# A change to a kernel

A Trainium2 kernel in Tile for eight cores. Each change is traced through the code before it is run; then its result is given, and at the end why.

## The inputs

From the reference program:

~~~python
D_MODEL = 1024
BATCH = 1
SEQ = 256
DEPTH = 1
HGRN_HEADS = 8
HGRN_DK = D_MODEL // HGRN_HEADS
HGRN_DV = D_MODEL // HGRN_HEADS
HGRN_CHUNK = 64
MOBA_HEADS = 8
MOBA_HD = D_MODEL // MOBA_HEADS
MOBA_BLOCK = 256
MOBA_TOPK = 3
MOBA_QCHUNK = 16
ROPE_THETA = 10000.0
D_FF = ((8 * D_MODEL + 3 * 256 - 1) // (3 * 256)) * 256
N_PROJ = 2 * HGRN_HEADS * HGRN_DK + 2 * HGRN_HEADS * HGRN_DV + 3 * MOBA_HEADS * MOBA_HD + 2 * D_MODEL
DN_ALPHA = (2.0 * DEPTH) ** 0.25
DN_BETA = (8.0 * DEPTH) ** -0.25
LN_EPS = 1e-5
RMS_EPS = 1e-6
kernel_name = 'hybrid_hgrn2_moba_deepnorm'
_drawn_inputs = setup_float32
def setup_float32(seed: int = 0) -> dict:
    key = jax.random.key(0)
    ks = jax.random.split(key, 16)
    def nrm(k, shape, scale):
        return jax.random.normal(k, shape, jnp.float32) * scale
    d_a = HGRN_HEADS * HGRN_DV
    d_b = MOBA_HEADS * MOBA_HD
    return {
        'x': nrm(ks[0], (BATCH, SEQ, D_MODEL), 1.0),
        'w_in': nrm(ks[1], (DEPTH, D_MODEL, N_PROJ), D_MODEL ** -0.5),
        'lb_logits': nrm(ks[2], (DEPTH + 1, HGRN_HEADS * HGRN_DK), 0.1),
        'hgrn_norm_w': 1.0 + nrm(ks[3], (DEPTH, d_a), 0.02),
        'w_branch_a': nrm(ks[4], (DEPTH, d_a, D_MODEL), d_a ** -0.5),
        'w_branch_b': nrm(ks[5], (DEPTH, d_b, D_MODEL), d_b ** -0.5),
        'b_gate': nrm(ks[6], (DEPTH, 2 * D_MODEL), 0.1),
        'w_out': nrm(ks[7], (DEPTH, D_MODEL, D_MODEL), D_MODEL ** -0.5 * DN_BETA),
        'ln1_w': 1.0 + nrm(ks[8], (DEPTH, D_MODEL), 0.02),
        'ln1_b': nrm(ks[9], (DEPTH, D_MODEL), 0.02),
        'w_ffn_in': nrm(ks[10], (DEPTH, D_MODEL, 2 * D_FF), D_MODEL ** -0.5),
        'w_ffn_down': nrm(ks[11], (DEPTH, D_FF, D_MODEL), D_FF ** -0.5 * DN_BETA),
        'ln2_w': 1.0 + nrm(ks[12], (DEPTH, D_MODEL), 0.02),
        'ln2_b': nrm(ks[13], (DEPTH, D_MODEL), 0.02),
    }
def setup_float32(seed=0):
    import zlib
    import numpy as np
    out = dict(_drawn_inputs(seed))
    spreads = {}
    factors = {'lb_logits': 8.0,
     'hgrn_norm_w': 24.97,
     'b_gate': 7.994,
     'ln1_w': 2.88,
     'ln1_b': 2.726,
     'ln2_w': 24.012,
     'ln2_b': 22.881,
     'w_branch_b': 3.19}
    for name, (base, spread) in spreads.items():
        noise = np.random.default_rng([zlib.crc32(name.encode()), seed]).standard_normal(out[name].shape)
        drawn = base * np.exp(spread * noise) if base else spread * noise
        out[name] = jnp.asarray(drawn.astype(out[name].dtype))
    for name, factor in factors.items():
        out[name] = (out[name] * factor).astype(out[name].dtype)
    return out
def setup_inputs():
    return {k: jnp.asarray(v).astype(jnp.bfloat16) for k, v in setup_float32(0).items()}
~~~

## The kernel

This version passes the check below.

~~~python
import numpy as np
import ml_dtypes
import concourse.bass as bass
import concourse.tile as tile
from concourse import mybir
from concourse.replica_groups import get_hbm_peer
BF = mybir.dt.bfloat16
F32 = mybir.dt.float32
A = mybir.AluOpType
AF = mybir.ActivationFunctionType
AX8 = ("core_a", "core_b", "hbm")
GROUP = [list(range(8))]
D = 1024
S = 256
NK = 8
FF = 2816
FC = FF // 8
ALPHA = 2.0 ** 0.25
LN_EPS = 1e-5
RMS_EPS = 1e-6
SCALE = 128 ** -0.5
LB_MIN = 5e-5
def input_shard_spec():
    return {
        "lb_logits": (None, AX8),
        "hgrn_norm_w": (None, AX8),
        "w_branch_a": (None, None, AX8),
        "w_branch_b": (None, None, AX8),
        "w_out": (None, None, AX8),
        "w_ffn_down": (None, AX8, None),
    }
def _rope_tables():
    half = 64
    inv = 10000.0 ** (-np.arange(half, dtype=np.float64) / half)
    ang = np.arange(S, dtype=np.float64)[None, :] * inv[:, None]
    c, s = np.cos(ang), np.sin(ang)
    t = np.concatenate([np.concatenate([c, c], 0), np.concatenate([-s, s], 0)], 1) * 128 ** -0.25
    return t.astype(ml_dtypes.bfloat16)
def _block_ones():
    i = np.arange(128) % 16
    return (i[:, None] == i[None, :]).astype(np.float32) / 1024
def kernel(tc: tile.TileContext, ins: dict, outs: list) -> None:
    nc = tc.nc
    V, SC, P, T, SY = nc.vector, nc.scalar, nc.gpsimd, nc.tensor, nc.sync
    out = outs[0]
    rope_d = nc.inline_tensor(_rope_tables(), name="rope_tab")
    bo_d = nc.inline_tensor(_block_ones(), name="blk_ones")
    with tc.sbuf_pool(name="sb", bufs=1) as sb, tc.psum_pool(name="ps", bufs=7) as pp, \
            tc.psum_pool(name="wp", bufs=1) as wpool:
        def tl(shape, dt, name):
            return sb.tile(shape, dt, name=name)
        def ps(name, dt=F32):
            n = 512 if dt == F32 else 1024
            return pp.tile([128, n], dt, name=name, tag="ps")
        xn = tl([128, 2, D], BF, "xn")
        xsrc = ins["x"][0].rearrange("(a p) d -> p a d", p=128)
        vrow = tl([19, 128], BF, "vrow")
        lrow = tl([2, 128], BF, "lrow")
        wz = tl([128, 512], BF, "wz")
        V.memset(wz[:], 0.0)
        rope = tl([128, 2, S], BF, "rope")
        SY.dma_start(out=rope[:], in_=rope_d[:, :].rearrange("p (c t) -> p c t", c=2))
        SY.dma_start(out=lrow[:], in_=ins["lb_logits"][:, :])
        for a in range(2):
            SC.dma_start(out=xn[:, a, :], in_=xsrc[:, a, :])
        pid = SY.partition_id()
        pid_p = P.partition_id()
        wr = ins["w_in"][0].rearrange("(k p) n -> p k n", p=128)
        G_HQ, G_HF, G_HI, G_HG, G_MQ, G_MK, G_MV, G_GA, G_GB = range(9)
        wt = {}
        pair, odd = (pid >> 1).with_bounds(max_val=3), pid & 1
        def load_group(g):
            t = tl([128, NK, 128], BF, f"w{g}")
            SY.dma_start(out=t[:], in_=wr[:, :, bass.ds(pid * 128 + g * 1024, 128)])
            wt[g] = t
        def load_pair(g0, g1):
            t = tl([128, NK, 256], BF, f"w{g0}")
            SY.dma_start(out=t[:], in_=wr[:, :, bass.ds(pair * 256 + odd * ((g1 - g0) * 1024) + g0 * 1024, 256)])
            wt[g0] = t
        def load_rows(r, v):
            SY.dma_start(out=vrow[r:r + v.shape[0], :], in_=v)
        def rows(nm):
            return ins[nm][0].rearrange("(r c) -> r c", c=128)
        load_group(G_HF)
        load_rows(0, rows("ln1_w"))
        load_pair(G_MQ, G_MK)
        load_rows(8, rows("ln1_b"))
        load_group(G_HQ)
        load_pair(G_HI, G_MV)
        load_rows(17, ins["b_gate"][0, bass.ds(pair * 256 + odd * 1024, 256)].rearrange("(a n) -> a n", a=2))
        load_rows(16, ins["hgrn_norm_w"][:, :])
        load_group(G_HG)
        wgate = tl([128, NK, 256], BF, "wgate")
        def load_gate(k0, k1):
            src = wr[:, k0:k1, bass.ds(pair * 256 + odd * 1024 + G_GA * 1024, 256)]
            SY.dma_start(out=wgate[:, k0:k1, :], in_=src)
        load_gate(0, 4)
        wb = {}
        def load_w(nm, gate):
            t = tl([128, NK, 128], BF, nm + "_t")
            if gate:
                gate(t[0:1, 0, 0:1])
            SY.dma_start(out=t[:], in_=ins[nm][0].rearrange("(p k) n -> p k n", k=NK))
            wb[nm] = t
        def v_gate(ap):
            V.memset(ap, 0.0)
        def s_gate(ap):
            SC.activation(ap, wz[0:1, 0:1], AF.Copy)
        wfi = tl([128, NK, 2, FC], BF, "wfi")
        wfd = tl([128, 3, D], BF, "wfd")
        bo = tl([128, 128], F32, "bo")
        lnv = tl([128, 4, 128], BF, "lnv")
        wfsrc = ins["w_ffn_in"][0].rearrange("(k p) n -> p k n", p=128)
        def load_wfi(k, n, eng=V):
            if eng is V:
                V.memset(wfi[0:1, k:k + n, 0, 0:1], 0.0)
            else:
                SC.activation(wfi[0:1, k:k + n, 0, 0:1], wz[0:1, 0:n].unsqueeze(2), AF.Copy)
            for i in range(k, k + n):
                SY.dma_start(out=wfi[:, i], in_=wfsrc[:, i, :].rearrange("p (j f) -> p j f", j=2)
                             [:, :, bass.ds(pid * FC, FC)])
        def load_wfi_half(k, j, gate):
            gate(wfi[0:1, k, j, 0:1])
            SY.dma_start(out=wfi[:, k, j, :], in_=wfsrc[:, k, j * FF:(j + 1) * FF][:, bass.ds(pid * FC, FC)])
        def load_wfd():
            V.memset(wfd[0:1, 0, 0:1], 0.0)
            SY.dma_start(out=wfd[:, 0:2, :], in_=ins["w_ffn_down"][0, 0:256].rearrange("(k p) n -> p k n", p=128))
            V.memset(wfd[0:1, 2, 0:1], 0.0)
            SY.dma_start(out=wfd[0:96, 2, :], in_=ins["w_ffn_down"][0, 256:352])
        def load_tail():
            V.memset(bo[0:1, 0:1], 0.0)
            SY.dma_start(out=bo[:], in_=bo_d[:, :])
            for i, nm in enumerate(("ln1_w", "ln1_b", "ln2_w", "ln2_b")):
                v = ins[nm][0].rearrange("(j c) -> j c", c=128)
                V.memset(lnv[0:1, i, 0:1], 0.0)
                SY.dma_start(out=lnv[:, i, :], in_=v.unsqueeze(1).broadcast_to([8, 16, 128]))
        ident = tl([128, 128], BF, "ident")
        P.memset(ident[:], 1.0)
        P.affine_select(out=ident[:], in_=ident[:], compare_op=A.is_equal, fill=0.0, base=0,
                        pattern=[[-1, 128]], channel_multiplier=1)
        mneg = tl([128, 128], BF, "mneg")
        P.memset(mneg[:], 0.0)
        P.affine_select(out=mneg[:], in_=mneg[:], compare_op=A.is_ge, fill=-30000.0, base=0,
                        pattern=[[-1, 128]], channel_multiplier=1)
        m01 = tl([128, 128], BF, "m01")
        P.memset(m01[:], 1.0)
        P.affine_select(out=m01[:], in_=m01[:], compare_op=A.is_ge, fill=0.0, base=0,
                        pattern=[[1, 128]], channel_multiplier=-1)
        zrow = wz[0:1, 0:128]
        kz, qz = [tl([128, 2, 8, 16], BF, n) for n in ("kz", "qz")]
        V.memset(kz[:, :, 4:8, :], 0.0)
        V.memset(qz[:, :, 0:4, :], 0.0)
        cst = tl([128, 8], F32, "cst")
        P.memset(cst[:, 0:1], 0.0)
        P.memset(cst[:, 1:2], LN_EPS)
        P.memset(cst[:, 2:3], -0.5)
        P.memset(cst[:, 3:4], RMS_EPS)
        P.memset(cst[:, 4:5], float(np.log(0.5)))
        xoa = tl([128, 2, 128], F32, "xoa")
        P.tensor_scalar(xoa[:], xn[:, :, bass.ds(pid_p * 128, 128)], ALPHA, None, A.mult)
        eps3 = tl([128, 3], F32, "eps3")
        P.memset(eps3[:], 0.0)
        P.memset(eps3[:, 1:2], LN_EPS * 128)
        H = range(2)
        yaA = [tl([128, NK, 128], BF, f"yaA{h}") for h in H]
        ybA = [tl([128, NK, 128], BF, f"ybA{h}") for h in H]
        gA = [tl([128, NK, 128], BF, f"gA{h}") for h in H]
        rA = [tl([128, NK, 128], BF, f"rA{h}") for h in H]
        stA = [tl([128, NK + 1, 3], F32, f"stA{h}") for h in H]
        for t in stA:
            P.memset(t[:, NK, :], 0.0)
            P.memset(t[:, NK, 1:2], D * LN_EPS)
        rO = [tl([128, 128], BF, f"rO{h}") for h in H]
        pA = [tl([128, NK, 128], BF, f"pA{h}") for h in H]
        oA = [tl([128, D], BF, f"oA{h}") for h in H]
        QK, HV = [tl([128, 2, S], BF, n) for n in ("QK", "HV")]
        GG = [tl([128, 2, 128], BF, f"GG{h}") for h in H]
        shared = [t[:] for l in ((QK, HV), GG, yaA, ybA, gA, rA, rO, pA, oA) for t in l] + [t[:, 0:NK, :] for t in stA]
        with tc.collective(replica_groups=GROUP, shared_outs=shared, sems=22) as cc:
            sems = list(cc.sems)
            def bcast(i, dst, src, **kw):
                inc = cc.remote_dma_broadcast_einops(dst, src, remote_sem=sems[i], local_sem=sems[20], **kw)
                cc.wait_inc(sems[20], nc.gpsimd.remote_dma_broadcast_local_sem_inc, acquire_for_writing=[src])
                cc.wait_inc(sems[i], inc, acquire=[dst])
            ET = mybir.EngineType
            def swap(i, dst, src):
                for arm in tc.SwitchCoreId([ET.Pool], n=128):
                    e = arm.logical % 2
                    peer = get_hbm_peer(arm.pa)
                    to = ((0x00ff, 1 - e, peer.peer_routing_id, peer.peer_pid),
                          (0xff00, e, arm.pa.rid, arm.pa.pnc))
                    cc.remote_dma_fused(
                        [bass.RemoteDMATransfer(
                            dma_engine_mask=m, srcs=[bass.Src(src[:, a, :])],
                            dsts=[bass.Dst(dst[:, e, :], rid=rid, pnc=pnc, write_sem=sems[i].sem)])
                            for m, a, rid, pnc in to], local_sem=sems[20])
                    cc.wait_inc(sems[20], 16, acquire_for_writing=[src[:]])
                cc.wait_inc(sems[i], 16, acquire=[dst[:]])
            man = tc.manual_schedule(engines={ET.PE, ET.Activation, ET.DVE, ET.Pool})
            man.__enter__()
            SC.preload_act_table_set("natural_log_exp_and_others")
            wps = wpool.tile([128, 512], F32, name="wps", tag="wp")
            def warm(n):
                for _ in range(n):
                    T.matmul(wps[:, 0:512], wz[:, 0:128], wz[:], start=True, stop=True)
            warm(6)
            xT = tl([128, NK, S], BF, "xT")
            for a in range(2):
                for q in range(2):
                    pt = ps(f"xt{a}{q}", BF)
                    for i in range(4):
                        k = 4 * q + i
                        T.transpose(pt[:, 128 * i:128 * (i + 1)], xn[:, a, 128 * k:128 * (k + 1)], ident[:])
                    dst = xT[:, 4 * q:4 * q + 4, 128 * a:128 * (a + 1)]
                    src = pt[:, 0:512].rearrange("p (k t) -> p k t", k=4)
                    if q == 0:
                        V.tensor_copy(dst, src)
                    else:
                        SC.activation(dst, src, AF.Copy)
            def projT(g, name, a=0):
                p = ps(name)
                for k in range(NK):
                    T.matmul(p[:, 0:S], wt[g][:, k, 128 * a:128 * (a + 1)], xT[:, k, :],
                             start=(k == 0), stop=(k == NK - 1))
                return p
            def projN(g, name, n=128):
                p = ps(name)
                for h in H:
                    for k in range(NK):
                        T.matmul(p[:, n * h:n * (h + 1)], xT[:, k, 128 * h:128 * (h + 1)], wt[g][:, k, :],
                                 start=(k == 0), stop=(k == NK - 1))
                return p
            pl = ps("pl", BF)
            T.transpose(pl[:, 0:2], lrow[:], ident[0:2, 0:2])
            lcol = tl([128, 2], F32, "lcol")
            V.tensor_copy(lcol[:], pl[:, 0:2])
            lt = tl([128, 8], F32, "lt")
            LD, LE, LP, LB, LBF, L1M = [slice(i, i + 1) for i in range(6)]
            V.tensor_tensor(lt[:, LD], lcol[:, 1:2], lcol[:, 0:1], A.subtract)
            V.tensor_scalar(lt[:, LD], lt[:, LD], 40.0, -40.0, A.min, A.max)
            SC.activation(lt[:, LE], lt[:, LD], AF.Exp)
            SC.activation(lt[:, LP], lt[:, LE], AF.Ln, bias=1.0)
            SC.activation(lt[:, LB], lt[:, LP], AF.Exp, scale=-1.0)
            p_hf = projT(G_HF, "p_hf")
            zc = tl([128, S], F32, "zc")
            V.tensor_scalar(zc[:], p_hf[:, 0:S], -40.0, None, A.max)
            V.tensor_scalar(lt[:, LBF], lt[:, LB], LB_MIN, None, A.max)
            V.tensor_tensor(lt[:, L1M], lt[:, LD], lt[:, LP], A.subtract)
            Ez = tl([128, S], F32, "Ez")
            SC.activation(Ez[:], zc[:], AF.Exp, scale=-1.0)
            l2 = tl([128, S], F32, "l2")
            SC.activation(l2[:], Ez[:], AF.Ln, scale=lt[:, LBF], bias=1.0)
            l1 = tl([128, S], F32, "l1")
            SC.activation(l1[:], Ez[:], AF.Ln, bias=1.0)
            SC.preload_act_table_set("exp_and_others")
            warm(3)
            p_qk0 = projT(G_MQ, "p_qk0", 0)
            p_qk = [p_qk0, [ps(f"p_qk1{u}") for u in H]]
            for u in H:
                for k in range(NK):
                    T.matmul(p_qk[1][u][:, 0:128], wt[G_MQ][:, k, 128:256], xT[:, k, 128 * u:128 * (u + 1)],
                             start=(k == 0), stop=(k == NK - 1))
            p_hq = projT(G_HQ, "p_hq")
            qkr = tl([128, 2, S], BF, "qkr")
            sw = tl([128, 2, S], BF, "sw")
            t0, t1 = [tl([128, 2, S], BF, f"qk_{i}") for i in range(2)]
            def qk_src(a, u):
                return (p_qk[0][:, 0:S], slice(0, S)) if a == 0 else \
                    (p_qk[1][u][:, 0:128], slice(128 * u, 128 * (u + 1)))
            def rope_swap(a, u=0):
                p, ts = qk_src(a, u)
                SC.activation(sw[64:128, a, ts], p[0:64], AF.Copy)
                SC.activation(sw[0:64, a, ts], p[64:128], AF.Copy)
            def rope_t0(a, u=0):
                p, ts = qk_src(a, u)
                V.tensor_tensor(t0[:, a, ts], p, rope[:, 0, ts], A.mult)
            def rope_t1(a):
                V.tensor_tensor(t1[:, a, :], sw[:, a, :], rope[:, 1, :], A.mult)
            def rope_add(a):
                V.tensor_tensor(qkr[:, a, :], t0[:, a, :], t1[:, a, :], A.add)
            rope_t0(0)
            G = tl([128, S], F32, "G")
            V.tensor_tensor_scan(G[:], l2[:], l1[:], 0.0, A.add, A.subtract)
            w1 = tl([128, S], F32, "w1")
            P.tensor_tensor(w1[:], zc[:], l1[:], A.add)
            Gv = G[:].rearrange("p (b s) -> p b s", s=16)
            aC = tl([128, S], F32, "aC")
            aCv = aC[:].rearrange("p (b s) -> p b s", s=16)
            rope_t0(1, 0)
            rope_t0(1, 1)
            V.tensor_tensor(aCv, Gv, Gv[:, :, 7:8].broadcast_to([128, 16, 16]), A.subtract)
            Mc = Gv[:, :, 7]
            ca = tl([128, 56], F32, "ca")
            M2 = Mc.rearrange("p (m u) -> p m u", u=2)
            M4 = Mc.rearrange("p (m u) -> p m u", u=4)
            M8 = Mc.rearrange("p (m u) -> p m u", u=8)
            c4 = lambda o: ca[:, o:o + 8].rearrange("p (m u) -> p m u", u=2)
            c8 = lambda o: ca[:, o:o + 8].rearrange("p (m u) -> p m u", u=4)
            kg = tl([128, S], F32, "kg")
            V.tensor_tensor(kg[:], w1[:], aC[:], A.add)
            P.tensor_tensor(ca[:, 0:8], M2[:, :, 1], M2[:, :, 0], A.subtract)
            P.tensor_tensor(c8(32), M8[:, :, 4:8], M8[:, :, 3:4].broadcast_to([128, 2, 4]), A.subtract)
            P.tensor_tensor(ca[:, 40:48], Mc[:, 7:8].broadcast_to([128, 8]), Mc[:, 0:8], A.subtract)
            P.tensor_tensor(ca[:, 48:56], Mc[:, 8:16], Mc[:, 7:8].broadcast_to([128, 8]), A.subtract)
            P.tensor_tensor(c4(8), M4[:, :, 1:2].broadcast_to([128, 4, 2]), M4[:, :, 0:2], A.subtract)
            P.tensor_tensor(c4(16), M4[:, :, 2:4], M4[:, :, 1:2].broadcast_to([128, 4, 2]), A.subtract)
            P.tensor_tensor(c8(24), M8[:, :, 3:4].broadcast_to([128, 2, 4]), M8[:, :, 0:4], A.subtract)
            rope_swap(0)
            rope_swap(1, 0)
            rope_swap(1, 1)
            cf = tl([128, 56], F32, "cf")
            SC.activation(cf[:], ca[:], AF.Exp)
            KC = tl([128, S], BF, "KC")
            SC.activation(KC[:], kg[:], AF.Exp, scale=-1.0, bias=lt[:, L1M])
            tq = tl([128, S], F32, "tq")
            SC.activation(tq[:], p_hq[:, 0:S], AF.Tanh, scale=0.5)
            eC = tl([128, S], BF, "eC")
            SC.activation(eC[:], aC[:], AF.Exp, bias=cst[:, 4:5])
            rope_t1(0)
            rope_add(0)
            rope_t1(1)
            V.memset(wgate[0:1, 4, 0:1], 0.0)
            load_gate(4, 8)
            rope_add(1)
            q1 = tl([128, S], BF, "q1")
            V.scalar_tensor_tensor(q1[:], tq[:], 1.0, p_hq[:, 0:S], A.add, A.mult)
            hvl = tl([128, 2, S], BF, "hvl")
            p_hv = [ps(f"p_hv{h}") for h in H]
            for h in H:
                for k in range(NK):
                    T.matmul(p_hv[h][:, 0:S], xT[:, k, 128 * h:128 * (h + 1)], wt[G_HI][:, k, :],
                             start=(k == 0), stop=(k == NK - 1))
            def hv_copy(h):
                src = p_hv[h][:, 0:S].rearrange("p (a c) -> p a c", a=2)
                SC.activation(hvl[:, :, 128 * h:128 * (h + 1)], src, AF.Copy)
            for h in H:
                hv_copy(h)
            QC = tl([128, S], BF, "QC")
            V.tensor_tensor(QC[:], q1[:], eC[:], A.mult)
            KB = tl([128, 8, 2, 16], BF, "KB")
            KC2 = KC[:].rearrange("p (m u s) -> p m u s", u=2, s=16)
            V.tensor_copy(KB[:, :, 1, :], KC2[:, :, 1, :])
            def lvl(src, b, first, off, name, eng=V, t=None):
                n = 128 // b
                u = b // 16
                t = t or tl([128, n, u, 16], BF, name)[:]
                sv = src[:].rearrange("p (m w u s) -> p m w u s", w=2, u=u, s=16)
                eng.tensor_tensor(t, sv[:, :, 0 if first else 1],
                                  cf[:, off:off + n * u].rearrange("p (m u) -> p m u", u=u)
                                  .unsqueeze(3).broadcast_to([128, n, u, 16]), A.mult)
                return t.rearrange("p m u s -> p (m u s)") if b != 64 else None
            swap(17, QK, qkr)
            qr, kr = QK[:, 0, :], QK[:, 1, :]
            lvl(KC, 64, True, 24, "K64", P, kz[:, :, 0:4, :])
            V.tensor_tensor(KB[:, :, 0, :], KC2[:, :, 0, :],
                            cf[:, 0:8].unsqueeze(2).broadcast_to([128, 8, 16]), A.mult)
            K32 = lvl(KC, 32, True, 8, "K32", P)
            Q32 = lvl(QC, 32, False, 16, "Q32")
            lvl(QC, 64, False, 32, "Q64", P, qz[:, :, 4:8, :])
            swap(18, HV, hvl)
            load_w("w_branch_b", s_gate)
            load_w("w_branch_a", s_gate)
            K128 = lvl(KC, 128, True, 40, "K128", P)
            Q128 = lvl(QC, 128, False, 48, "Q128", P)
            KBf = KB[:].rearrange("p m u s -> p m (u s)")
            hv, mv = [HV[:, j, :].rearrange("p (h c) -> p h c", h=2) for j in range(2)]
            def hgrn_scores(h, a_ps=None):
                a_ps = a_ps or ps(f"a{h}")
                ze = [t[:, h].rearrange("p u s -> p (u s)") for t in (kz, qz)]
                T.matmul(a_ps[:, 0:128], wz[:, 0:128], wz[:, 0:128], start=True, stop=False)
                for b in range(2):
                    o = 32 * (2 * h + b)
                    T.matmul(a_ps[64 * b:64 * b + 32, 64 * b + 32:64 * b + 64], K32[:, o:o + 32], Q32[:, o:o + 32],
                             start=False, stop=False)
                for b in range(4):
                    m = 4 * h + b
                    t0 = 128 * h + 32 * b
                    T.matmul(a_ps[32 * b:32 * b + 16, 32 * b:32 * b + 16], KC[:, t0:t0 + 16], QC[:, t0:t0 + 16],
                             start=False, stop=False)
                    T.matmul(a_ps[32 * b:32 * b + 32, 32 * b + 16:32 * b + 32], KBf[:, m, :],
                             QC[:, t0 + 16:t0 + 32], start=False, stop=False)
                T.matmul(a_ps[:, 0:128], *ze, start=False, stop=True)
                return a_ps
            def hgrn_mask(h, a_ps):
                aT = tl([128, 128], BF, f"aT{h}")
                V.tensor_tensor(aT[:], a_ps[:, 0:128], m01[:], A.mult)
                return aT
            def hgrn_eps(h):
                o_ps = ps(f"o{h}")
                V.memset(o_ps[:, 128:129], (RMS_EPS * 128) ** 0.5)
                return o_ps
            def hgrn_mm(h, o_ps, aT, aT2):
                if h:
                    T.matmul(o_ps[:, 0:128], aT2[:], hv[:, 0, :], start=True, stop=False)
                T.matmul(o_ps[:, 0:128], aT[:], hv[:, h, :], start=(h == 0), stop=True)
            def hgrn_sq(h, o_ps):
                st = tl([128, 4], F32, f"rst{h}")
                sq = tl([128, 129], BF, f"rsq{h}")
                SC.activation(sq[:], o_ps[:, 0:129], AF.Square, scale=2 * 128 ** -0.5, accum_out=st[:, 0:1])
                P.tensor_tensor(st[:, 1:2], st[:, 0:1], cst[:, 2:3], A.pow)
                return st
            def diag(col, name):
                t = tl([128, 128], BF, name)
                V.tensor_scalar(t[:], ident[:], col, None, A.mult)
                return t
            def hgrn_u(h, o_ps, hgs):
                u = tl([128, 128], BF, f"u{h}")
                V.tensor_tensor(u[:], o_ps[:, 0:128], hgs[:], A.mult)
                return u
            def hgrn_send(h, u, dg):
                yt = ps(f"yt{h}")
                T.matmul(yt[:, 0:128], u[:], dg[:], start=True, stop=True)
                yT = tl([128, 128], BF, f"yaT{h}")
                V.tensor_scalar(yT[:], yt[:, 0:128], vcol[:, 16:17], None, A.mult)
                bcast(2 * h + 1, yaA[h][:], yT[:], repeat="R (a k) t -> S (R a) k t", sizes=dict(k=8))
            def att_scores(h):
                n = 128 * (h + 1)
                s_ps = ps(f"s{h}")
                T.matmul(s_ps[:, 0:n], qr[:, 128 * h:128 * (h + 1)], kr[:, 0:n], start=True, stop=False)
                T.matmul(s_ps[:, n - 128:n], ident[:], mneg[:], start=False, stop=True)
                return s_ps
            def att_max(h, s_ps):
                sm = tl([128, 4], F32, f"sm{h}")
                V.reduce_max(sm[:, 0:1], s_ps[:, 0:128 * (h + 1)], axis=mybir.AxisListType.X, negate=True)
                return sm
            def att_exp(h, s_ps, sm):
                n = 128 * (h + 1)
                pr = tl([128, n], BF, f"pr{h}")
                SC.activation(pr[:], s_ps[:, 0:n], AF.Exp, bias=sm[:, 0:1], accum_out=sm[:, 2:3])
                return pr, sm
            def att_tr(h, pr, dg, pt=None):
                n = 128 * (h + 1)
                pt = pt or ps(f"pt{h}")
                for j in range(h + 1):
                    T.matmul(pt[:, 128 * j:128 * (j + 1)], pr[:, 128 * j:128 * (j + 1)], dg[:], start=True, stop=True)
                pT = tl([128, n], BF, f"pT{h}")
                V.tensor_copy(pT[:], pt[:, 0:n])
                return pT
            def att_diag(h, sm):
                V.reciprocal(sm[:, 3:4], sm[:, 2:3])
                return diag(sm[:, 3:4], f"dp{h}")
            y_ps = [None, None]
            def att_mm(h, pT):
                y_ps[h] = ps(f"yb{h}")
                for j in range(h + 1):
                    T.matmul(y_ps[h][:, 0:128], mv[:, j, :], pT[:, 128 * j:128 * (j + 1)],
                             start=(j == 0), stop=(j == h))
            def att_send(h):
                yT = tl([128, 128], BF, f"ybT{h}")
                V.tensor_copy(yT[:], y_ps[h][:, 0:128])
                bcast(2 * h, ybA[h][:], yT[:], repeat="R (a k) t -> S (R a) k t", sizes=dict(k=8))
            def merge_mm(h, j):
                w, y = ((wb["w_branch_a"], yaA[h]), (wb["w_branch_b"], ybA[h]))[j]
                z = ps(f"z{j}{h}")
                for k in range(NK):
                    T.matmul(z[:, 0:128], w[:, k, :], y[:, k, :], start=(k == 0), stop=(k == NK - 1))
                return z
            m_ = {}
            def merge_mul(h, j, z):
                m_[h, j] = tl([128, 128], BF, f"m{j}{h}")
                V.scalar_tensor_tensor(m_[h, j][:], GG[h][:, j, :], 1.0, z[:, 0:128], A.add, A.mult)
            def merge_send(h):
                g = tl([128, 128], BF, f"g{h}")
                V.tensor_tensor(g[:], m_[h, 0][:], m_[h, 1][:], A.add)
                bcast(4 + h, gA[h][:], g[:], repeat="R (a k) t -> S (R a) k t", sizes=dict(k=8))
            p_hg = [None, None]
            hgs = [tl([128, 128], F32, f"hgs{h}") for h in H]
            th = [tl([128, 128], F32, f"th{h}") for h in H]
            def hg_mm(h):
                p_hg[h] = ps(f"p_hg{h}")
                for k in range(NK):
                    T.matmul(p_hg[h][:, 0:128], xT[:, k, 128 * h:128 * (h + 1)], wt[G_HG][:, k, :],
                             start=(k == 0), stop=(k == NK - 1))
                SC.activation(th[h][:], p_hg[h][:, 0:128], AF.Tanh, scale=0.5)
                if h == 0:
                    load_wfi_half(7, 0, s_gate)
            def hg_mul(h):
                V.scalar_tensor_tensor(hgs[h][:], th[h][:], 1.0, p_hg[h][:, 0:128], A.add, A.mult)
            p_g = [wps, None]
            vgb = tl([128, 2], F32, "vgb")
            def gate_mm(h, a, k0, k1):
                dst = p_g[h][:, 128 * a:128 * (a + 1)]
                for k in range(k0, k1):
                    T.matmul(dst, wgate[:, k, 128 * a:128 * (a + 1)], xT[:, k, 128 * h:128 * (h + 1)],
                             start=(k == 0), stop=(k == NK - 1))
            ggl = [tl([128, 2, 128], BF, f"ggl{h}") for h in H]
            def gate_send(h):
                for a in range(2):
                    SC.activation(ggl[h][:, a, :], p_g[h][:, 128 * a:128 * (a + 1)], AF.Tanh, scale=0.5,
                                  bias=vgb[:, a:a + 1])
                    if (h, a) == (1, 0):
                        load_wfi(1, 2, SC)
            o0 = hgrn_eps(0)
            s0 = att_scores(0)
            s1 = att_scores(1)
            sm0 = att_max(0, s0)
            e0 = att_exp(0, s0, sm0)
            sm1 = att_max(1, s1)
            e1 = att_exp(1, s1, sm1)
            a0 = hgrn_scores(0)
            hg_mm(0)
            V.reciprocal(e0[1][:, 3:4], e0[1][:, 2:3])
            aT0 = hgrn_mask(0, a0)
            dp0 = diag(e0[1][:, 3:4], "dp0")
            a1 = ps("a1")
            pv = ps("pv", BF)
            hgrn_mm(0, o0, aT0, None)
            pT0 = att_tr(0, e0[0], dp0)
            rsq0 = hgrn_sq(0, o0)
            load_wfi(0, 1, SC)
            hg_mul(0)
            gate_mm(0, 0, 0, 4)
            att_mm(0, pT0)
            att_send(0)
            u0 = hgrn_u(0, o0, hgs[0])
            gate_mm(0, 0, 4, 8)
            T.transpose(pv[:, 0:19], vrow[:], ident[0:19, 0:19])
            vcol = tl([128, 17], F32, "vcol")
            SC.activation(vcol[:, 0:8], pv[:, 0:8], AF.Copy, scale=D ** 0.5)
            SC.activation(vcol[:, 8:17], pv[:, 8:17], AF.Copy)
            SC.activation(vgb[:], pv[:, 17:19], AF.Copy, scale=0.5)
            dg0 = diag(rsq0[:, 1:2], "dg0")
            dp1 = att_diag(1, e1[1])
            o1 = hgrn_eps(1)
            a2 = ps("a2")
            pt1 = ps("pt1")
            gate_mm(0, 1, 0, 4)
            hgrn_send(0, u0, dg0)
            gate_mm(0, 1, 4, 8)
            gate_send(0)
            load_w("w_out", s_gate)
            swap(19, GG[0], ggl[0])
            hgrn_scores(1, a1)
            T.matmul(a2[:, 0:128], K128, Q128, start=True, stop=True)
            aT2 = tl([128, 128], BF, "aT2")
            SC.activation(aT2[:], a2[:, 0:128], AF.Copy)
            aT1 = hgrn_mask(1, a1)
            pT1 = att_tr(1, e1[0], dp1, pt1)
            hg_mm(1)
            hgrn_mm(1, o1, aT1, aT2)
            rsq1 = hgrn_sq(1, o1)
            att_mm(1, pT1)
            att_send(1)
            hg_mul(1)
            load_wfi_half(7, 1, v_gate)
            u1 = hgrn_u(1, o1, hgs[1])
            zb, za = merge_mm(0, 1), merge_mm(0, 0)
            merge_mul(0, 1, zb)
            dg1 = diag(rsq1[:, 1:2], "dg1")
            merge_mul(0, 0, za)
            p_g[1] = wps
            gate_mm(1, 0, 0, 8)
            merge_send(0)
            hgrn_send(1, u1, dg1)
            gate_mm(1, 1, 0, 8)
            gate_send(1)
            SC.preload_act_table_set("silu_and_others")
            swap(21, GG[1], ggl[1])
            wo = wb["w_out"]
            rN = [tl([128, 128], BF, f"rN{h}") for h in H]
            def mix_mm(h):
                rn = ps(f"rn{h}")
                for k in range(NK):
                    T.matmul(rn[:, 0:128], gA[h][:, k, :], wo[:, k, :], start=(k == 0), stop=(k == NK - 1))
                return rn
            def mix(h, rn):
                st = tl([128, 3], F32, f"pst{h}")
                V.scalar_tensor_tensor(rN[h][:], rn[:, 0:128], 0.5, xoa[:, h, :], A.mult, A.add,
                                       accum_out=st[:, 0:1])
                return st
            def mix_sq(h, st):
                sq = tl([128, 128], BF, f"rnsq{h}")
                V.scalar_tensor_tensor(sq[:], rN[h][:], 1.0, rN[h][:], A.mult, A.mult, accum_out=st[:, 1:2])
                V.tensor_scalar(st[:, 2:3], st[:, 0:1], -1.0 / D, None, A.mult)
                bcast(8 + h, stA[h][:, 0:NK, :], st[:], repeat="R p f -> S p R f")
            def ln1_red(h):
                o = tl([128, 8], F32, f"ln1{h}")
                V.tensor_reduce(o[:, 0:3], stA[h][:].rearrange("p r f -> p f r"), axis=mybir.AxisListType.X, op=A.add)
                return o
            def ln1_stats(h, o):
                V.scalar_tensor_tensor(o[:, 3:4], o[:, 0:1], o[:, 2:3], o[:, 1:2], A.mult, A.add)
                P.tensor_tensor(o[:, 5:6], o[:, 3:4], cst[:, 2:3], A.pow)
                return o[:, 2:3], o[:, 5:6]
            def center(eng, dst, src, o):
                eng.tensor_scalar(dst, src, *o, A.add, A.mult)
            xh = [tl([128, 128], BF, f"xh{h}") for h in H]
            def send_own(h):
                bcast(10 + h, rO[h][:], xh[h][:], rearrange="R (S p) c -> S (R p) c")
            def ffn_mm(h, x, k0, k1, hp=None):
                hp = hp or [ps(f"h{j}{h}") for j in range(2)]
                for k in range(k0, k1):
                    for j in range(2):
                        T.matmul(hp[j][:, 0:FC], x[:, k, :], wfi[:, k, j, :], start=(k == 0), stop=(k == NK - 1))
                return hp
            def ffn_act(h, hp):
                s = tl([128, FC], BF, f"fs{h}")
                SC.activation(s[:], hp[0][:, 0:FC], AF.Silu)
                act = tl([128, FC], BF, f"act{h}")
                V.tensor_tensor(act[:], hp[1][:, 0:FC], s[:], A.mult)
                return act
            def ffn_tr(h, act, dve=False):
                at = ps(f"at{h}", BF)
                T.transpose(at[:, 0:128], act[:, 0:128], ident[:])
                T.transpose(at[:, 128:256], act[:, 128:256], ident[:])
                T.transpose(at[0:96, 256:384], act[:, 256:352], ident[:])
                aT = tl([128, 3, 128], BF, f"actT{h}")
                V.tensor_copy(aT[:, 0:2, :], at[:, 0:256].rearrange("p (f t) -> p f t", f=2))
                if dve:
                    V.tensor_copy(aT[0:96, 2, :], at[0:96, 256:384])
                else:
                    SC.activation(aT[0:96, 2, :], at[0:96, 256:384], AF.Copy)
                return aT
            def ffn_down(h, aT, n, f0=0, f1=3, dp=None):
                dp = dp or ps(f"dp{n}{h}")
                for f in range(f0, f1):
                    kk = 128 if f < 2 else 96
                    T.matmul(dp[:, 0:512], aT[0:kk, f, :], wfd[0:kk, f, :][:, 512 * n:512 * (n + 1)],
                             start=(f == 0), stop=(f == 2))
                return dp
            parts = [tl([128, 2, 512], BF, f"part{h}") for h in H]
            def part_copy(h, n, dp):
                SC.activation(parts[h][:, n, :], dp[:, 0:512], AF.Copy)
                if n:
                    bcast(12, pA[0][:], parts[0][:].rearrange("p a b -> p (a b)"),
                          rearrange="R (S p) (j c) -> S (j p) R c", sizes=dict(j=8))
            def own(h):
                t = tl([128, 128], F32, f"x1n{h}")
                V.scalar_tensor_tensor(t[:], rO[h][:], D ** 0.5, lnv[:, 0, :], A.mult, A.mult)
                V.tensor_tensor(t[:], t[:], lnv[:, 1, :], A.add)
                return t
            def final_sum(h, x1):
                yp = ps(f"yp{h}")
                for r in range(NK):
                    T.matmul(yp[:, 0:128], ident[:], pA[h][:, r, :], start=(r == 0), stop=(r == NK - 1))
                z = tl([128, 128], F32, f"z2{h}")
                st = tl([128, 3], F32, f"fst{h}")
                V.scalar_tensor_tensor(z[:], x1[:], ALPHA, yp[:, 0:128], A.mult, A.add, accum_out=st[:, 0:1])
                V.tensor_scalar(st[:, 2:3], st[:, 0:1], -1.0, None, A.mult)
                sq = tl([128, 128], BF, f"fsq{h}")
                V.scalar_tensor_tensor(sq[:], z[:], 1.0, z[:], A.mult, A.mult, accum_out=st[:, 1:2])
                return z, st
            fob = [tl([128, 128], BF, f"fob{h}") for h in H]
            def final_t(h, z, bp, o):
                t = tl([128, 128], F32, f"fo{h}")
                V.scalar_tensor_tensor(t[:], z[:], bp[:, 0:1], lnv[:, 2, :], A.subtract, A.mult)
                return t, o
            def final_ln(h, bp, z, st):
                T.matmul(bp[:, 0:3], bo[:], st[:], start=False, stop=True)
                o = tl([128, 8], F32, f"fln{h}")
                V.tensor_scalar(o[:, 1:2], bp[:, 0:1], bp[:, 2:3], bp[:, 1:2], A.mult, A.add)
                SC.activation(o[:, 3:4], o[:, 1:2], AF.Ln)
                SC.activation(o[:, 2:3], o[:, 3:4], AF.Exp, scale=-0.5)
                return final_t(h, z, bp, o) if h == 0 else (z, bp, o)
            def final_out(h, t, o):
                ob = fob[h]
                V.scalar_tensor_tensor(ob[:], t[:], o[:, 2:3], lnv[:, 3, :], A.mult, A.add)
                bcast(14 + h, oA[h][:], ob[:], repeat="R (j p) c -> S (R p) (j c)", sizes=dict(j=8))
                SY.dma_start(out=out[0, 128 * h:128 * (h + 1), :], in_=oA[h][:])
            zb = merge_mm(1, 1)
            st0 = mix(0, mix_mm(0))
            za = merge_mm(1, 0)
            mix_sq(0, st0)
            bcast(6, rA[0][:], rN[0][:], repeat="R p c -> S p R c")
            merge_mul(1, 1, zb)
            merge_mul(1, 0, za)
            merge_send(1)
            load_wfi(3, 4)
            warm(4)
            so0 = ln1_stats(0, ln1_red(0))
            xn1 = [tl([128, NK, 128], BF, f"xn1{h}") for h in H]
            x1T = [tl([128, NK, 128], BF, f"x1T{h}") for h in H]
            xt = {}
            def x1n(h, k, so, eng=V):
                center(eng, xn1[h][:, k:k + 2, :], rA[h][:, k:k + 2, :], so)
            def x1tr(h, *ks):
                for k in ks:
                    T.transpose(xt[h, k], xn1[h][:, k, :], ident[:])
            def x1t(h, k):
                dst, w, b = x1T[h][:, k, :], vcol[:, k:k + 1], vcol[:, 8 + k:9 + k]
                if k % 2:
                    SC.activation(dst, xt[h, k], AF.Identity, scale=w, bias=b)
                else:
                    V.tensor_scalar(dst, xt[h, k], w, b, A.mult, A.add)
            xtb = [ps(f"xtb{i}", BF) for i in range(4)]
            for h in H:
                for k in range(NK):
                    xt[h, k] = xtb[k % 4][:, 0:128]
            x1n(0, 0, so0)
            x1n(0, 6, so0, P)
            x1n(0, 2, so0)
            x1tr(0, 0, 1)
            rn1 = mix_mm(1)
            hp0 = [ps(f"h{j}0") for j in range(2)]
            hp1 = [rn1, wps]
            x1t(0, 1)
            x1t(0, 0)
            x1tr(0, 2, 3)
            x1n(0, 4, so0)
            x1t(0, 3)
            st1 = mix(1, rn1)
            x1t(0, 2)
            ffn_mm(0, x1T[0], 0, 1, hp0)
            x1tr(0, 4, 5)
            x1t(0, 5)
            mix_sq(1, st1)
            x1t(0, 4)
            bcast(7, rA[1][:], rN[1][:], repeat="R p c -> S p R c")
            load_wfd()
            ffn_mm(0, x1T[0], 1, 2, hp0)
            x1tr(0, 6, 7)
            x1t(0, 7)
            x1t(0, 6)
            ffn_mm(0, x1T[0], 2, 8, hp0)
            so1 = ln1_stats(1, ln1_red(1))
            x1n(1, 0, so1)
            x1n(1, 6, so1, P)
            x1n(1, 2, so1)
            x1tr(1, 0, 1)
            x1t(1, 1)
            x1t(1, 0)
            x1n(1, 4, so1)
            x1tr(1, 2, 3)
            x1t(1, 3)
            x1t(1, 2)
            for h, so in ((0, so0), (1, so1)):
                center(P, xh[h][:], rN[h][:], so)
                send_own(h)
            load_tail()
            ffn_mm(1, x1T[1], 0, 1, hp1)
            x1tr(1, 4, 5)
            x1t(1, 5)
            x1t(1, 4)
            ffn_mm(1, x1T[1], 1, 2, hp1)
            x1tr(1, 6, 7)
            x1t(1, 7)
            x1t(1, 6)
            act0 = ffn_act(0, hp0)
            ffn_mm(1, x1T[1], 2, 6, hp1)
            aT0 = ffn_tr(0, act0)
            ffn_mm(1, x1T[1], 6, 8, hp1)
            s1 = tl([128, FC], BF, "fs1")
            act1 = tl([128, FC], BF, "act1")
            at1 = ps("at1", BF)
            aT1 = tl([128, 3, 128], BF, "actT1")
            CS = (slice(0, 256), slice(256, FC))
            for c in CS:
                SC.activation(s1[:, c], hp1[0][:, c], AF.Silu)
            dn0 = ffn_down(0, aT0, 0)
            for c in CS:
                V.tensor_tensor(act1[:, c], hp1[1][:, c], s1[:, c], A.mult)
            part_copy(0, 0, dn0)
            dn0b = ffn_down(0, aT0, 1, 0, 1)
            for f in range(2):
                T.transpose(at1[:, 128 * f:128 * (f + 1)], act1[:, 128 * f:128 * (f + 1)], ident[:])
            V.tensor_copy(aT1[:, 0:2, :], at1[:, 0:256].rearrange("p (f t) -> p f t", f=2))
            at1b = ps("at1b", BF)
            T.transpose(at1b[0:96, 0:128], act1[:, 256:352], ident[:])
            V.tensor_copy(aT1[0:96, 2, :], at1b[0:96, 0:128])
            ffn_down(0, aT0, 1, 1, 3, dn0b)
            part_copy(0, 1, dn0b)
            for n in range(2):
                for u in range(2):
                    dp = ps(f"dp{n}{u}1")
                    for f in range(3):
                        kk = 128 if f < 2 else 96
                        T.matmul(dp[:, 0:256], aT1[0:kk, f, :],
                                 wfd[0:kk, f, 512 * n + 256 * u:512 * n + 256 * (u + 1)],
                                 start=(f == 0), stop=(f == 2))
                    dst = parts[1][:, n, 256 * u:256 * (u + 1)]
                    if u == 0:
                        V.tensor_copy(dst, dp[:, 0:256])
                    else:
                        SC.activation(dst, dp[:, 0:256], AF.Copy)
                bcast(13 + 3 * n, pA[1][64 * n:64 * (n + 1)], parts[1][:, n, :], rearrange="R (S p) (j c) -> S (j p) R c",
                      sizes=dict(j=4))
            SC.preload_act_table_set("natural_log_exp_and_others")
            x1_0 = own(0)
            x1_1 = own(1)
            bp = [ps(f"bp2{h}") for h in H]
            for h in H:
                T.matmul(bp[h][:, 0:3], bo[:], eps3[:], start=True, stop=False)
            z0 = final_sum(0, x1_0)
            z1 = final_sum(1, x1_1)
            f0 = final_ln(0, bp[0], *z0)
            f1 = final_ln(1, bp[1], *z1)
            final_out(0, *f0)
            final_out(1, *final_t(1, *f1))
            P.memset(fob[1][0:1, 0:1], 0.0)
            man.__exit__(None, None, None)
~~~

## The check

Each version is built for the chip and then run in the instruction-level simulator with its race detector on. The run must end, and the outputs must be finite and agree with the reference within bounds. A version can fail by a data race, a semaphore race, a deadlock, NaN or inf, wrong values, a read of memory that it has not written, or a refusal by the build. The simulator fills memory that was never written with NaN and refuses most reads of bytes that still belong to an earlier tile. Tile gives a tile its slot at its first write; tiles of one tag take their slots in the order in which the code first writes them, while other ready work may be reordered; a deadlock over slots is found when the kernel is built. The race detector takes semaphore waits and drains, with what follows from them, as order. Queue order serves between TensorE's matmuls and transposes, except in the row-tile case below; on another engine it does not order a compute instruction's write after an earlier compute instruction's read, whatever the distance. It also counts as data races, when nothing orders them, two engines on one PSUM bank and 32-partition quadrant, reads included; two matmuls from different row tiles of one tiling mode into one bank and quadrant; and two Pool instructions in which different Q7 cores both read or both write the same 16 partitions, the cores being counted from each operand's start partition. A wait on an engine's compute instruction covers its earlier compute instructions. Most reads of SBUF or PSUM bytes last written under another tensor's name are refused, padding included.

## Change 1, to the kernel above

~~~diff
--- before.py
+++ after.py
@@ -158,9 +158,6 @@
         P.memset(cst[:, 4:5], float(np.log(0.5)))
         xoa = tl([128, 2, 128], F32, "xoa")
         P.tensor_scalar(xoa[:], xn[:, :, bass.ds(pid_p * 128, 128)], ALPHA, None, A.mult)
-        eps3 = tl([128, 3], F32, "eps3")
-        P.memset(eps3[:], 0.0)
-        P.memset(eps3[:, 1:2], LN_EPS * 128)
         H = range(2)
         yaA = [tl([128, NK, 128], BF, f"yaA{h}") for h in H]
         ybA = [tl([128, NK, 128], BF, f"ybA{h}") for h in H]
@@ -176,12 +173,13 @@
         QK, HV = [tl([128, 2, S], BF, n) for n in ("QK", "HV")]
         GG = [tl([128, 2, 128], BF, f"GG{h}") for h in H]
         shared = [t[:] for l in ((QK, HV), GG, yaA, ybA, gA, rA, rO, pA, oA) for t in l] + [t[:, 0:NK, :] for t in stA]
-        with tc.collective(replica_groups=GROUP, shared_outs=shared, sems=22) as cc:
+        with tc.collective(replica_groups=GROUP, shared_outs=shared, sems=21) as cc:
             sems = list(cc.sems)
-            def bcast(i, dst, src, **kw):
+            def bcast(i, dst, src, wait=True, **kw):
                 inc = cc.remote_dma_broadcast_einops(dst, src, remote_sem=sems[i], local_sem=sems[20], **kw)
                 cc.wait_inc(sems[20], nc.gpsimd.remote_dma_broadcast_local_sem_inc, acquire_for_writing=[src])
-                cc.wait_inc(sems[i], inc, acquire=[dst])
+                if wait:
+                    cc.wait_inc(sems[i], inc, acquire=[dst])
             ET = mybir.EngineType
             def swap(i, dst, src):
                 for arm in tc.SwitchCoreId([ET.Pool], n=128):
@@ -555,7 +553,7 @@
             gate_mm(1, 1, 0, 8)
             gate_send(1)
             SC.preload_act_table_set("silu_and_others")
-            swap(21, GG[1], ggl[1])
+            swap(16, GG[1], ggl[1])
             wo = wb["w_out"]
             rN = [tl([128, 128], BF, f"rN{h}") for h in H]
             def mix_mm(h):
@@ -585,7 +583,9 @@
                 eng.tensor_scalar(dst, src, *o, A.add, A.mult)
             xh = [tl([128, 128], BF, f"xh{h}") for h in H]
             def send_own(h):
-                bcast(10 + h, rO[h][:], xh[h][:], rearrange="R (S p) c -> S (R p) c")
+                bcast(10, rO[h][:], xh[h][:], rearrange="R (S p) c -> S (R p) c", wait=False)
+                if h:
+                    cc.wait_inc(sems[10], 32, acquire=[t[:] for t in rO])
             def ffn_mm(h, x, k0, k1, hp=None):
                 hp = hp or [ps(f"h{j}{h}") for j in range(2)]
                 for k in range(k0, k1):
@@ -633,9 +633,8 @@
                 for r in range(NK):
                     T.matmul(yp[:, 0:128], ident[:], pA[h][:, r, :], start=(r == 0), stop=(r == NK - 1))
                 z = tl([128, 128], F32, f"z2{h}")
-                st = tl([128, 3], F32, f"fst{h}")
+                st = tl([128, 2], F32, f"fst{h}")
                 V.scalar_tensor_tensor(z[:], x1[:], ALPHA, yp[:, 0:128], A.mult, A.add, accum_out=st[:, 0:1])
-                V.tensor_scalar(st[:, 2:3], st[:, 0:1], -1.0, None, A.mult)
                 sq = tl([128, 128], BF, f"fsq{h}")
                 V.scalar_tensor_tensor(sq[:], z[:], 1.0, z[:], A.mult, A.mult, accum_out=st[:, 1:2])
                 return z, st
@@ -645,17 +644,20 @@
                 V.scalar_tensor_tensor(t[:], z[:], bp[:, 0:1], lnv[:, 2, :], A.subtract, A.mult)
                 return t, o
             def final_ln(h, bp, z, st):
-                T.matmul(bp[:, 0:3], bo[:], st[:], start=False, stop=True)
+                T.matmul(bp[:, 0:2], bo[:], st[:], start=True, stop=True)
                 o = tl([128, 8], F32, f"fln{h}")
-                V.tensor_scalar(o[:, 1:2], bp[:, 0:1], bp[:, 2:3], bp[:, 1:2], A.mult, A.add)
-                SC.activation(o[:, 3:4], o[:, 1:2], AF.Ln)
+                V.tensor_scalar(o[:, 1:2], bp[:, 0:1], bp[:, 0:1], bp[:, 1:2], A.mult, A.subtract)
+                SC.activation(o[:, 3:4], o[:, 1:2], AF.Ln, scale=-1.0, bias=cst[:, 1:2])
                 SC.activation(o[:, 2:3], o[:, 3:4], AF.Exp, scale=-0.5)
                 return final_t(h, z, bp, o) if h == 0 else (z, bp, o)
             def final_out(h, t, o):
                 ob = fob[h]
                 V.scalar_tensor_tensor(ob[:], t[:], o[:, 2:3], lnv[:, 3, :], A.mult, A.add)
-                bcast(14 + h, oA[h][:], ob[:], repeat="R (j p) c -> S (R p) (j c)", sizes=dict(j=8))
-                SY.dma_start(out=out[0, 128 * h:128 * (h + 1), :], in_=oA[h][:])
+                n = h + 1
+                for i, sem in enumerate(((14,), (15, 11))[h]):
+                    q, c = slice(128 // n * i, 128 // n * (i + 1)), slice(D // n * i, D // n * (i + 1))
+                    bcast(sem, oA[h][:, c], ob[q, :], repeat="R (j p) c -> S (R p) (j c)", sizes=dict(j=NK // n))
+                    SY.dma_start(out=out[0, 128 * h:128 * (h + 1), c], in_=oA[h][:, c])
             zb = merge_mm(1, 1)
             st0 = mix(0, mix_mm(0))
             za = merge_mm(1, 0)
@@ -771,14 +773,13 @@
                         V.tensor_copy(dst, dp[:, 0:256])
                     else:
                         SC.activation(dst, dp[:, 0:256], AF.Copy)
-                bcast(13 + 3 * n, pA[1][64 * n:64 * (n + 1)], parts[1][:, n, :], rearrange="R (S p) (j c) -> S (j p) R c",
-                      sizes=dict(j=4))
+                bcast(13, pA[1][64 * n:64 * (n + 1)], parts[1][:, n, :], rearrange="R (S p) (j c) -> S (j p) R c",
+                      sizes=dict(j=4), wait=False)
+            cc.wait_inc(sems[13], 32, acquire=[pA[1][:]])
             SC.preload_act_table_set("natural_log_exp_and_others")
             x1_0 = own(0)
             x1_1 = own(1)
             bp = [ps(f"bp2{h}") for h in H]
-            for h in H:
-                T.matmul(bp[h][:, 0:3], bo[:], eps3[:], start=True, stop=False)
             z0 = final_sum(0, x1_0)
             z1 = final_sum(1, x1_1)
             f0 = final_ln(0, bp[0], *z0)
~~~

### Trace

1. The hunks, in order.
   - `eps3` and its two Pool memsets are removed (SBUF, [128,3] F32).
   - `sems=22` becomes 21. `bcast` gains `wait=True`, which guards the wait on `sems[i]`.
   - The `swap` of `GG[1]` moves from index 21 to 16.
   - `send_own` uses index 10 for both halves, with one wait of 32 that acquires both `rO` tiles.
   - `fst{h}` shrinks to [128,2] and its negated column goes.
   - `final_ln` becomes one start-and-stop matmul into `bp[:, 0:2]`, a new `tensor_scalar`, and Ln with scale -1 and a bias column.
   - `final_out` splits half 1 into two sends on semaphores 15 and 11, each with its output DMA.
   - The two sends into `pA[1]` share index 13, with one wait of 32.
   - The opening `eps3` matmuls into `bp` (tag "ps") go.

2. Is any semaphore index out of range or used for two purposes? With 21 semaphores the legal indices are 0 to 20.
   - The attention and HGRN sends use 0, 2 and 1, 3. `merge_send` uses 4 and 5, the `rA` sends 6 and 7, and the `stA` sends 8 and 9.
   - `send_own` uses 10, `part_copy` 12, the two `pA[1]` sends 13, and the output sends 14, 15 and 11.
   - The swaps use 17, 18, 19 and 16. The local semaphore is 20.
   - Index 16 was freed, because `13 + 3 * n` at n=1 is now 13. Index 11 was freed, because `10 + h` is now 10. Index 21 appears nowhere any more. No index collides.

3. Can the wait on `sems[10]` be met too early?
   - Trip h=0 sends `xh[0]` into `rO[0]`, waits for local completion on `sems[20]`, and leaves the remote count alone. Trip h=1 does the same for `rO[1]`, then runs `cc.wait_inc(sems[10], 32, acquire=[t[:] for t in rO])`.
   - No wait stands at 16, so partial increments of the second send cannot pass for the first. This is the hazard that the Trainium skill's DMA page names for two transfers in flight on one semaphore. A single wait on the whole sum avoids it, provided each send contributes 16.

4. Is each contribution 16? The old code took it from the returned `inc`, and the body of `remote_dma_broadcast_einops` is not printed. The printed `swap` counts 8 engines from each of two transfers and waits 16, so one complete receipt there is 16. If the same 16 engines are shared among eight destinations, each sender gives 2 per destination, and eight senders make 16. Two sends then give 32. This part stays conditional on the helper, and no printed line contradicts it.

5. Are the `pA[1]` sends covered?
   - n=0 writes partitions 0 to 63 from `parts[1][:, 0, :]`. With j=4 and S=8, p is 16 and c is 128, so the destination is [64, 8, 128].
   - n=1 writes partitions 64 to 127. The wait of 32 follows the loop and acquires all of `pA[1]`.
   - The first reader is `final_sum(1, x1_1)`, after that wait. Every byte is acquired under its own name. `pA[0]` keeps its own wait on 12.

6. Does delaying a remote wait block a peer? Both sends are issued before the wait of 32, and each is preceded only by its local wait. Every core runs the same sequence, so all 32 increments are issued without any core first needing the 32. No cycle forms.

7. Does the new variance keep its sign and epsilon?
   - `bo` holds 1/1024 where partitions agree modulo 16. Eight partitions, each summing 128 features, give column 0 the mean m and column 1 the second moment E.
   - The old row was m·(-m) + (E + eps). The `eps3` term gave 8 · 128 · eps / 1024 = eps.
   - The new `V.tensor_scalar(..., bp[:, 0:1], bp[:, 0:1], bp[:, 1:2], A.mult, A.subtract)` gives m² - E, which is minus the variance.
   - `AF.Ln, scale=-1.0, bias=cst[:, 1:2]` then computes ln(variance + 1e-5), because `P.memset(cst[:, 1:2], LN_EPS)` wrote that column. Exp with -0.5 gives the inverse root. The values agree and the argument is positive.

8. Are these operands legal? The `tensor_scalar` has one PSUM tensor input and two F32 PSUM pointer scalars. The Trainium skill's PSUM page excludes pointer scalars from its limit of one PSUM tensor. The Ln bias is an F32 [128,1] SBUF column. The Ln and Exp set is preloaded before these lines. Both columns of `st` are written by `accum_out` before the matmul reads [128,2].

9. Is `bp` read unwritten, or stale through `has_written`? The matmul now has `start=True`, so it overwrites columns 0 and 1. Column 2 is read nowhere: `final_t` reads `bp[:, 0:1]`. Nothing needs the removed opening group.

10. Do the seven slots of tag "ps" still turn over? First writes now run yp0, yp1, bp0, bp1, instead of bp0, bp1, yp0, yp1. The earlier down-projection tiles are freed by copies that depend on none of these four. Four late tiles fit in seven slots, each in its own bank, and the last read of each needs no later slot. No deadlock follows.

11. Does the split output land correctly?
    - For h=0, n=1, so q=0:128, c=0:1024 and j=8, as before.
    - For h=1, i=0: q=0:64, c=0:512, j=4. p is 16, the destination rows are 8·16=128 and the columns 4·128=512.
    - For h=1, i=1: q=64:128 and c=512:1024. Partitions 64 to 127 hold feature chunks 4 to 7, because `pA[1]` was filled as (j p) with n=1 in the upper half. The columns match.
    - Each DMA reads only the half acquired on 15 or 11, and the DRAM regions are disjoint.

12. Does the closing `P.memset(fob[1][0:1, 0:1], 0.0)` still cover the last send? It touches partition 0, which belongs to the first half and is acquired by that half's local wait. The second send reads partitions 64 to 127, so no bytes overlap. The second local wait has its own `cc.wait_inc(sems[20], ...)`. If that call puts a wait on Pool, as its place inside the Pool-only arms of `swap` suggests, the memset follows it. If it only tags the region, the last local increments could remain unwaited at exit. The printed lines do not settle this, so a small risk stays.

13. Weighing: indices, layouts, arithmetic, PSUM state and slots all close. The riskiest access is the read of `rO` and `pA[1]` after a merged wait. It is closed by the single waits of 32 after both sends, given 16 per send. What remains open is the unprinted count, which could give a race or a hang, and the final local wait, which could give a semaphore race. Neither is shown to fail, so the forecast is a pass.

Verdict before the run: it passes the check (chance of passing: 73 in 100).

### Result

The version failed with a semaphore race.

~~~text
concourse.bass_interp.WorkerRaceCondition: Worker process crashed during simulation: 1 (exit code 1), 2 (exit code 1), 4 (exit code 1), 5 (exit code 1), 6 (exit code 1), 7 (exit code 1), 8 (exit code 1)
Worker 1 raised bass_rust.SemaphoreRace: Pool (I-1959) waits for semaphore $121 collective_20_88 >= 336, which can be met by Pool (I-370) (incremented it to 16), Pool (I-635) (incremented it to 32), Pool (I-969) (incremented it to 48), Pool (I-1000) (incremented it to 64), Pool (I-1021) (incremented it to 80), Pool (I-1312) (incremented it to 96), Pool (I-1354) (incremented it to 112), Pool (I-1361) (incremented it to 128), Pool (I-1387) (incremented it to 144), Pool (I-1676) (incremented it to 160), Pool (I-1679) (incremented it to 176), Pool (I-1688) (incremented it to 192), Pool (I-1745) (i [cut]
(The other workers' errors are in this exception's `raised`, and on stderr.)
~~~

## Trying a fix

The message has Pool (I-1959) waiting for `sems[20]` >= 336; its list is cut before the last increments. Each send adds 16: nineteen precede `final_out`, making 304; the sends on 14, 15 and 11 make 320, 336 and 352. `wait_inc` only declares a count, so nothing holds the send on 11 until 336 is reached, and its increments can meet that wait early. I-1959 is likely the closing memset: `fob[1][0:1, 0:1]` lies in `ob[0:64]`, whose local count is 336. Step 12 saw that region but feared only an unwaited exit. Splitting half 1 in `final_out` set this off. A repair can make this write wait for 352, which counts every local increment; a partition of `ob[64:128]` does so and keeps the split.

~~~diff
--- before.py
+++ after.py
@@ -787,4 +787,4 @@
             final_out(0, *f0)
             final_out(1, *final_t(1, *f1))
-            P.memset(fob[1][0:1, 0:1], 0.0)
+            P.memset(fob[1][64:65, 0:1], 0.0)
             man.__exit__(None, None, None)
~~~

Partition 64 is a source of the send on 11 alone, so the memset waits for 352, the full total, and no local increment is left uncounted. No other source is rewritten after its send. The memset still adds no buffer or semaphore. The waits of 32 on 10 and 13 count both their sends. What remains is how the closing waits treat the smaller count 336, and a numerical or layout fault in the new tail hidden so far; both look unlikely. Chance of passing: 87 in 100.

The patched version passed the check.

The pass confirms that moving the closing write to the last send's source removes the race. That I-1959 is this memset was inferred, and the run bears it out, since nothing else changed. It does not show that an early overwrite ever took place, and the patched version was not run on a chip. The patch cures the fault: the write now waits for the full total. It gives up no part of the change.

## Why change 1 failed

The rule comes from the message: a wait for a count must not be reachable by different sets of increments, unless the uncounted ones are ordered after it or after those it counts. Before the change half 1 was one send, the last, so the same closing memset waited for the final total.

The skill's DMA page warns that a later transfer can fill an earlier one's count; an early overwrite of that one element was not run or shown. On a chip such a fill could let the memset zero that element before the send on 15 has read it; the printed run does not show that this happens.

The trace in hindsight. Step 12 went wrong. It asked whether the memset's bytes overlap the second send ("so no bytes overlap") and never asked which count partition 0 waits for. Its "small risk" of increments unwaited at exit is another mechanism: every announced count is waited for at the end. Summing the sends on `sems[20]` before and after the change would have shown the memset waiting one send short of the total.

Step 2 checked that indices do not collide, but did not recount `sems[20]`, which all sends share. Step 3 said that trip h=0 "waits for local completion on `sems[20]`", and step 6 that each send is preceded by its local wait. Both are false: `cc.wait_inc` by default holds nothing; a later write of the named source waits for the count. Step 12's idea that it may put a wait on Pool fails likewise.

Steps 4 and 5 hold: each push send brings 16 to a receiver, so the merged waits of 32 are sound.

To carry over. When a send is split or added on a shared local semaphore, recount its total. Check that any later write of a send's source waits for the whole total, or that the sends left out of its count are ordered after that wait or after the increments that it counts.
